# A change to a kernel

A Trainium2 kernel in raw Bass. Each change is traced through the code before it is run; then its result is given, and at the end why.

## The inputs

From the reference program:

~~~python
D_MODEL = 1024
BATCH = 1
SEQ = 512
DEPTH = 2
DEC_BATCH = 1
DEC_SEQ = 64
PAST_LEN = 256
CHUNK = 64
N_A = DEPTH // 2
N_B = DEPTH - N_A
A_HEADS = 16
Q_LORA = 384
KV_LORA = 256
NOPE_DIM = 64
ROPE_DIM = 32
V_DIM = 64
QK_DIM = NOPE_DIM + ROPE_DIM
ROPE_THETA = 10000.0
Q_BLOCK = 128
B_HEADS = 16
B_HEAD_DIM = D_MODEL // B_HEADS
LEFT_CHUNKS = 8
B_WINDOW = LEFT_CHUNKS * CHUNK
REL_CLIP = 128
P_HEADS = 8
N_KEYS = 128
N_EXPERTS = N_KEYS * N_KEYS
P_DKEY = 128
P_HALF = P_DKEY // 2
P_TOPK = 16
PEER_BLOCK = 128
NEG = -1e30
kernel_name = "yoco_mla_band_peer_stream_step"
_drawn_inputs = setup_inputs
def setup_inputs(seed: int = 0) -> dict:
    key = jax.random.key(seed)
    ks = iter(jax.random.split(key, 48))
    def nrm(shape, scale):
        return jax.random.normal(next(ks), shape, jnp.float32) * scale
    def gain(shape):
        return 1.0 + nrm(shape, 0.05)
    D = D_MODEL
    b_cache = min(B_WINDOW, PAST_LEN)
    return {
        "x_prompt": nrm((BATCH, SEQ, D), 1.0),
        "x_sample": nrm((DEC_BATCH, DEC_SEQ, D), 1.0),
        "c_prompt": nrm((BATCH, D), 1.0),
        "c_sample": nrm((DEC_BATCH, D), 1.0),
        "cache_a_ckv": nrm((N_A, DEC_BATCH, PAST_LEN, KV_LORA), 1.0),
        "cache_a_krope": nrm((N_A, DEC_BATCH, PAST_LEN, ROPE_DIM), 1.0),
        "cache_b_k": nrm((DEC_BATCH, b_cache, B_HEADS, B_HEAD_DIM), 1.0),
        "cache_b_v": nrm((DEC_BATCH, b_cache, B_HEADS, B_HEAD_DIM), 1.0),
        "ada_w": nrm((DEPTH, D, 6 * D), 0.5 * D ** -0.5),
        "ada_b": nrm((DEPTH, 6 * D), 0.02),
        "norm_mix_w": gain((DEPTH, D)),
        "norm_ffn_w": gain((DEPTH, D)),
        "a_w_in": nrm((N_A, D, Q_LORA + KV_LORA + ROPE_DIM), D ** -0.5),
        "a_q_lora_norm": gain((N_A, Q_LORA)),
        "a_kv_lora_norm": gain((N_A, KV_LORA)),
        "a_w_uq": nrm((N_A, Q_LORA, A_HEADS * QK_DIM), Q_LORA ** -0.5),
        "a_w_ukv": nrm((N_A, KV_LORA, A_HEADS * (NOPE_DIM + V_DIM)), KV_LORA ** -0.5),
        "a_q_norm": gain((N_A, QK_DIM)),
        "a_k_norm": gain((N_A, QK_DIM)),
        "a_w_o": nrm((N_A, A_HEADS * V_DIM, D), (A_HEADS * V_DIM) ** -0.5),
        "kv_ada_w": nrm((D, 2 * D), 0.5 * D ** -0.5),
        "kv_ada_b": nrm((2 * D,), 0.02),
        "kv_norm_w": gain((D,)),
        "b_w_kv": nrm((D, 2 * B_HEADS * B_HEAD_DIM), D ** -0.5),
        "b_k_norm": gain((B_HEAD_DIM,)),
        "b_w_q": nrm((N_B, D, B_HEADS * B_HEAD_DIM), D ** -0.5),
        "b_q_norm": gain((N_B, B_HEAD_DIM)),
        "b_rel_bias": nrm((N_B, B_HEADS, 2 * REL_CLIP + 1), 0.5),
        "b_w_o": nrm((N_B, B_HEADS * B_HEAD_DIM, D), (B_HEADS * B_HEAD_DIM) ** -0.5),
        "p_w_q": nrm((DEPTH, D, P_HEADS * P_DKEY), D ** -0.5),
        "p_subkeys": nrm((DEPTH, P_HEADS, 2, N_KEYS, P_HALF), P_HALF ** -0.5),
        "p_u": nrm((DEPTH, N_EXPERTS, D), D ** -0.5),
        "p_v": nrm((DEPTH, N_EXPERTS, D), P_HEADS ** -0.5),
    }
def setup_inputs(seed=0):
    import zlib
    import numpy as np
    out = dict(_drawn_inputs(seed))
    spreads = {}
    factors = {'cache_a_krope': 3.75,
     'norm_ffn_w': 2.802,
     'a_q_lora_norm': 8.0,
     'a_q_norm': 8.0,
     'a_k_norm': 8.0,
     'b_q_norm': 8.0,
     'b_rel_bias': 2.943}
    for name, (base, spread) in spreads.items():
        noise = np.random.default_rng([zlib.crc32(name.encode()), seed]).standard_normal(out[name].shape)
        drawn = base * np.exp(spread * noise) if base else spread * noise
        out[name] = __import__('jax').numpy.asarray(drawn.astype(out[name].dtype))
    for name, factor in factors.items():
        out[name] = (out[name] * factor).astype(out[name].dtype)
    return out
~~~

## The kernel

This version passes the check below. Parts that the changes do not touch are left out, as marked.

~~~python
from contextlib import ExitStack
import numpy as np
import concourse.bass as bass
from concourse import mybir
F32 = mybir.dt.float32
U32 = mybir.dt.uint32
ALU = mybir.AluOpType
ACT = mybir.ActivationFunctionType
AX = mybir.AxisListType
D = 1024
C = D // 128
SEQ = 512
DEC = 64
PAST = 256
CHUNK = 64
HEADS = 16
Q_LORA = 384
KV_LORA = 256
NOPE = 64
ROPE = 32
HALF = ROPE // 2
QK = NOPE + ROPE
VD = 64
LAT = Q_LORA + KV_LORA + ROPE
BD = 64
REL = 128
PH = 8
NKEYS = 128
TOPK = 16
NEG = -1e30
LOWEST = -3.0e38
AT_SQUARES, AT_NORM, AT_TURN, AT_GAIN = 6, 8, 10, 12
EPS = 1e-6
TILES = 5
PT = SEQ // 128
ROWS = [128] * PT + [DEC]
MODS = 14
ADA_BLOCK = 512
ADA_BLOCKS = MODS * D // ADA_BLOCK
ADA_GROUPS = ADA_BLOCKS // 4
EARLY = 3
LATE = EARLY + 2
RAMP = ["ll" + "AAAlAAlAAA" + "BBBBlBBlBB" + "lClClClClCl", "aal" * 8 + "aaaaa", "ssssLssLL",
        "ccpccpl" * 4 + "e" + "ccpccpl" * 3 + "cpcpl" + "cp" * 5 + "e" + "cp" * 3,
        "bddp" * 9 + "bbdd" * 6 + "t" + "rdrdr" + "d" * 13 + "rrr", "kdh" * 17 + "f" + "kdhkdhhh"]
U_SLOTS = 4
V_SLOTS = 8
STRIDE = 32
WINDOW = 64
EXPERTS = PH * TOPK
COLS = [EXPERTS] * PT + [EXPERTS // 2]
FIRST = 4
STRIP = 512
WIDE, NARROW = 4, 4
CANDIDATES = WIDE * TOPK + (TOPK - WIDE) * NARROW
ORDER = [PT] + list(range(PT))
# ... lines 57 to 62 stand in the diff
    return 0 if t < PT else 1
def build(nc, a, o):
    ctx = ExitStack()
    with ctx:
        def sb(name, n, parts=128, dt=F32):
            return ctx.enter_context(nc.sbuf_tensor(name, [parts, n], dt))
        sem_names = {}
        def sem(name):
            if name not in sem_names:
                sem_names[name] = ctx.enter_context(nc.semaphore(name))
            return sem_names[name]
        X = sb("X", TILES * D)
        G = sb("G", 2 * D)
        A = sb("A", 43936)
        ident = sb("ident", 128)
        eps = sb("eps", 1)
        rope = sb("rope", PT * ROPE)
        rows_r = sb("rows_r", Q_LORA + KV_LORA)
        qkw = sb("qkw", 2 * QK)
        modT = sb("modT", 2 * MODS * C)
        normw = sb("normw", 5 * C)
        gain = sb("gain", 2 * 5 * C)
        iota = sb("iota", TOPK)
        masks = sb("masks", 128 + CHUNK)
        stat = sb("stat", 112)
        cs = sb("cs", 32 * C)
        head_gain = sb("head_gain", 2)
        cT = sb("cT", 3 * 2 * C)
        P = ctx.enter_context(nc.psum_tensor("P", [128, 8, 512], F32))
        xt = [X[:, t * D:(t + 1) * D] for t in range(TILES)]
        G_mix, G_ffn = G[:, 0:D], G[:, D:2 * D]
        def chunks(at):
            return A[:, at:at + D].rearrange("p (c n) -> p c n", c=C)
        def matrix(at, n, c):
            return A[:, at:at + c * n].rearrange("p (c n) -> p c n", c=c)
        u_slot = [A[:, D * b:D * (b + 1)] for b in range(U_SLOTS)]
        v_slot = [A[:, D * b:D * (b + 1)] for b in range(U_SLOTS, U_SLOTS + V_SLOTS)]
        spread = A[:, 12288:14368]
        spread_at = A[:, 12288:14336].rearrange("p (i x) -> p i x", x=STRIDE)
        w_pq = matrix(14368, D, C)
        ringA = [A[:, 22560 + 1792 * b:24352 + 1792 * b] for b in range(2)]
        ringB = [A[:, 22560 + 1152 * b:23712 + 1152 * b] for b in range(2)]
        strips = [A[:, at:at + STRIP] for at in (24864, 24864 + STRIP, 38688, 38688 + STRIP)]
        probs = [A[:, 26144 + 512 * b:26656 + 512 * b] for b in range(2)]
        probT = [A[:, 27168 + 512 * b:27680 + 512 * b].rearrange("p (b n) -> p b n", n=128) for b in range(2)]
        turner = [A[:, 28192 + 128 * b:28320 + 128 * b] for b in range(2)]
        w_o = [A[:, 28448 + D * b:28448 + D * (b + 1)] for b in range(2)]
        oT = chunks(30496)
        qTp = oT
        xn = A[:, 31520:32544]
        hT = chunks(32544)
# ... lines 114 to 168 left out
        for stage in range(UNITS - 1):
            norms.append((f"ffn{(stage + 1) // TILES}", ORDER[(stage + 1) % TILES]))
            if MIDDLE <= stage < MIDDLE + TILES:
                norms.append(("mid", ORDER[stage - MIDDLE]))
        norm_at = {x: i for i, x in enumerate(norms)}
        NORM_BANK = {"ffn0": 0, "mid": 0, "ffn1": 0}
        KEYS_A = [("past", 0), ("past", 1), ("new", PT)] + [("new", t) for t in range(PT)]
# ... lines 176 to 183 left out
        for n in range(EARLY, len(KEYS_A)):
# ... lines 185 to 195 left out
            if ahead < TILES:
                uses += parts("latT", ahead, 2)
            uses += parts("keysT", n, 4)
        uses += parts("qT", TILES - 1, 4)
        banks, before = {}, {}
        for i, x in enumerate(uses):
            banks[x] = i % 6 if i < sample_uses else 6 + i % 2
            before[x] = [y for y in uses[:i] if banks[y] == banks[x]][-1:]
        def bank_of(*use):
            return banks[use]
        def emptied(kind, i, x):
            if kind == "xn":
                return ("half_modulated", i + 1) if x == 0 else ("hT_ready", norm_at["mix0", ORDER[i]] + 1)
            name, parts = {"keys": ("k_copied", 2), "values": ("v_copied", 2), "lat": ("lat_copied", 2), "latT": ("latents_copied", 2),
                           "q": ("q_copied", 4), "qT": ("qT_copied", 4), "keysT": ("keysT_copied", 4)}[kind]
            return name, parts * i + x + 1
        def scratch(name, *shape):
            return nc.dram_tensor(name, shape, F32).ap()
        mod_dram = scratch("mod_scratch", 2, MODS, D)
        qA_dram = scratch("qA_scratch", TILES, HEADS, QK, 128)
        kA_dram = [scratch("kAp_scratch", HEADS, QK, SEQ), scratch("kAs_scratch", HEADS, QK, PAST + DEC)]
        vA_dram = [scratch("vAp_scratch", C, 128, PT, 128), scratch("vAs_scratch", C, 128, 3, 128)]
        qB_dram = scratch("qB_scratch", TILES, C, 128, 128)
        kB_dram = [scratch("kBp_scratch", C, 128, SEQ), scratch("kBs_scratch", C, 128, DEC)]
        vB_dram = [scratch("vBp_scratch", C, 128, PT, 128), scratch("vBs_scratch", C, DEC, 128)]
        def unit(layer, k):
            return layer * TILES + k
        def place(u):
            return u // TILES, u % TILES
        def mods_of(lo, hi):
            if lo < 1:
                return first_mods
            if lo < EARLY:
                return early_mods[:, ADA_BLOCK * (lo - 1):ADA_BLOCK * (hi - 1)]
            if lo < LATE:
                return late_mods[:, ADA_BLOCK * (lo - EARLY):ADA_BLOCK * (hi - EARLY)]
            return early_mods[:, ADA_BLOCK * (lo - LATE):ADA_BLOCK * (hi - LATE)]
        def mods_bank(g):
            return 6 + g % 2 if g < LATE else g - 3
        def piece_slot(p):
            slots = [q % 3 if q < 9 else 1 + (q + 1) % 2 if q < 4 * LATE else 3 + q % 2 for q in range(p + 1)]
            return ada_w[slots[p]], f"ada_w{slots[p]}_loaded", 16 * slots.count(slots[p])
        def ada_b(lo, hi, q):
            return a["ada_b"].rearrange("(g q n) -> q g n", q=4, n=ADA_BLOCK)[q][lo:hi]
        def mod_rows(lo, hi, q):
            return mod_dram.rearrange("s j n -> s (j n)").rearrange("s (g q n) -> s q g n", q=4, n=ADA_BLOCK)[:, q, lo:hi, :]
        def piece_rows(p):
            g, c = p // 4, 2 * ADA_BLOCK * (p % 4)
            return a["ada_w"][4 * g:4 * g + 4].rearrange("b p n -> p b n")[:, :, c:c + 2 * ADA_BLOCK]
        def has_middle(stage):
# ... lines 246 to 255 stand in the diff
            return 1 if u >= ALONE else ROWS[ORDER[u % TILES]] // STRIDE
        def added_at(u, rows=0):
            return sum(ROWS[ORDER[i % TILES]] // together(i) for i in range(u)) + (rows // together(u) if rows else 0)
        def v_at(u):
            return sum(ROWS[ORDER[i % TILES]] for i in range(u))
        def row_slot(u, i):
            at = v_at(u) + i
            if u < UNITS - 1:
                return v_slot[at % V_SLOTS], f"v{at % V_SLOTS}_gathered", 16 * (at // V_SLOTS + 1)
            b, turn = i % (V_SLOTS + U_SLOTS), i // (V_SLOTS + U_SLOTS)
            if b < V_SLOTS:
                return v_slot[b], f"v{b}_gathered", 16 * (v_at(u) // V_SLOTS + turn + 1)
            return u_slot[b - V_SLOTS], f"u{b - V_SLOTS}_gathered", 16 * (u_at(UNITS) // U_SLOTS + turn + 1)
        def keys_loaded(pair):
            return 16 * sum(3 if p // C == 5 and ORDER[0] == PT else 2 for p in range(pair % 2, pair + 1, 2))
        def values_loaded(pair):
            return 16 * sum(1 if ORDER[p // C % TILES] < PT else 2 for p in range(pair % 2, pair + 1, 2))
        def keys_of(t):
            return 128 * (t + 1) if t < PT else PAST + DEC
        def blocks_of(t):
            n = keys_of(t)
            return [min(128, n - s) for s in range(0, n, 128)]
        class Chain:
            def __init__(self, eng, name):
                self.eng, self.sem, self.n = eng, sem(name), 0
            def __call__(self, ins):
                self.n += 1
                ins.then_inc(self.sem, 1)
                self.eng.wait_ge(self.sem, self.n)
        def pull(side, n=1):
            for _ in range(n):
                next(side, None)
        block = ctx.enter_context(nc.Block())
        @block.sync
        def _(sp):
            def load(dst, src, name, **kw):
                sp.dma_start(dst, src, **kw).then_inc(sem(name), 16)
            def rows_of(t):
                return slice(t * 128, (t + 1) * 128)
            def biases_of_mods(lo, hi, name):
                for q in range(4):
                    load(mods_of(lo, hi)[32 * q:32 * q + 2, :].rearrange("s (g n) -> s g n", n=ADA_BLOCK),
                         ada_b(lo, hi, q).partition_broadcast(2), name)
            def pass_mods(lo, hi, name):
                sp.wait_ge(sem("mods_summed"), hi)
                for q in range(4):
                    load(mod_rows(lo, hi, q), mods_of(lo, hi)[32 * q:32 * q + 2, :].rearrange("s (g n) -> s g n", n=ADA_BLOCK), f"{name}_stored")
                sp.wait_ge(sem(f"{name}_stored"), 16 * 4)
                for s in range(2):
                    load(modTv[:, s, 2 * lo:2 * hi, :], mod_dram[s, 2 * lo:2 * hi, :].rearrange("j (p c) -> p j c", c=C), f"{name}_loaded")
# ... lines 306 to 327 left out
            def attention(layer, k):
# ... lines 329 to 349 left out
                def values(g):
# ... lines 351 to 360 left out
                    elif t < PT:
# ... lines 362 to 391 left out
            def rows_of_selection():
                sp.wait_ge(sem("values_summed"), HEADS)
                for c in range(C):
                    if c == 3:
                        sp.wait_ge(sem("out_chunks"), C)
                    elif c >= 4:
# ... lines 398 to 440 left out
            for u in range(1, UNITS):
                layer, k = place(u)
# ... lines 443 to 463 left out
                elif u == 2:
                    projections_stored(len(KEYS_A))
                    sp.wait_ge(sem("lat_stored"), 32 * TILES)
                    sp.wait_ge(sem("q_turned"), 4 * TILES)
                    sp.wait_ge(sem("keys_turned"), 4 * len(KEYS_A))
# ... lines 469 to 480 left out
        def _(pe):
# ... lines 482 to 508 left out
            def block_rows(n):
                kind, k = KEYS_A[n]
# ... lines 511 to 529 left out
            def multiply_values(n, half):
# ... lines 531 to 533 left out
                ins.then_inc(sem("v_multiplied"), 1)
# ... lines 535 to 562 left out
            def multiply_queries(i, x):
# ... lines 564 to 569 left out
                ins.then_inc(sem("q_multiplied"), 1)
            def turn_heads(kind, x, rows, r, b, name):
                for h in range(4):
                    ins = pe.transpose(P[0:QK, b, h * 128:h * 128 + r], rows.rearrange("p (h e) -> p h e", h=HEADS)[0:r, 4 * x + h, :], ident[0:r, 0:r])
# ... lines 574 to 582 left out
            def project(n):
# ... lines 584 to 613 left out
                if n == len(KEYS_A) - 1:
# ... lines 615 to 711 left out
            def select(layer, k):
                t, u = ORDER[k], unit(layer, k)
                if u:
                    pe.wait_ge(sem("expertsT_ready"), u)
# ... lines 716 to 756 left out
            def turn_experts(layer, k):
                t, u = ORDER[k], unit(layer, k)
                pe.wait_ge(sem("experts_chosen"), 2 * u + 2)
                pe.wait_ge(sem("mixed"), min(u + 2, UNITS))
# ... lines 761 to 777 left out
            def add_values(layer, k, m):
# ... lines 779 to 782 left out
                for first in range(0, js, n):
                    for j in range(first, first + n):
                        _, name, count = row_slot(u, m * js + j)
                        pe.wait_ge(sem(name), count)
                    for b in range(2):
                        for j in range(first, first + n):
                            row, _, _ = row_slot(u, m * js + j)
                            w = STRIDE * ((m * js + j) % WINDOW) + STRIDE - 1 - m
                            ins = pe.matmul(Y[32 * j:32 * j + 32, b, :], spread[:, w:w + STRIDE], row[:, 512 * b:512 * b + 512],
# ... lines 792 to 819 left out
            def project_rest():
                for n in range(EARLY, len(KEYS_A)):
# ... lines 822 to 828 left out
            for part in RAMP:
                for x in part:
                    pull(steps.get(x, iter(())))
            pe.wait_ge(sem("qT_copied"), 4 * TILES)
            pe.wait_ge(sem("keysT_copied"), 4 * len(KEYS_A))
            for stage in range(UNITS + 1):
                ready = select(*place(stage + 1)) if stage + 1 < UNITS else iter(())
                between = middle(stage - MIDDLE) if has_middle(stage) else iter(())
                heads = attention(*place(stage + 2)) if stage + 2 < UNITS else iter(())
                if stage == 0:
                    continue
                if stage:
                    u = stage - 1
                    turn_weights(*place(u))
                    if u:
                        pe.wait_ge(sem("experts_added"), u)
                    for m in range(STRIDE):
                        add_values(*place(u), m)
                        if stage == 1 and m == 8:
                            turn_experts(0, 1)
                        if 8 <= m < 14 if stage == 1 else 1 <= m < 7:
                            pull(ready)
                        if m in (7, 14, 16):
                            pull(between)
                        elif 8 <= m < 14:
                            pull(between, 4)
                        pull(heads, pulls(stage, m))
                for left in (ready, between, heads):
                    for _ in left:
                        pass
                if stage + 1 < UNITS:
                    turn_experts(*place(stage + 1))
        @block.scalar
        def _(act):
# ... lines 863 to 882 left out
            def block(n):
                kind, k = KEYS_A[n]
                return (0, k) if kind == "new" and k < PT else (1, k if kind == "past" else 2)
            def block_rows(n):
                kind, k = KEYS_A[n]
# ... lines 888 to 904 left out
            def copy_values(n):
# ... lines 906 to 908 left out
                for half in range(2):
                    act.wait_ge(sem("v_multiplied"), 2 * n + half + 1)
# ... lines 911 to 962 left out
            def copy_latents(i):
                r = ROWS[ORDER[i]]
                if i >= 2:
                    act.wait_ge(sem("v_multiplied"), 2 * (i + 1))
                    act.wait_ge(sem("q_multiplied"), 4 * (i - 1))
# ... lines 968 to 971 left out
            def copy_raw_queries(i, x):
                r = ROWS[ORDER[i]]
                act.wait_ge(sem("q_multiplied"), 4 * i + x + 1)
# ... lines 975 to 1000 left out
            def project(n):
# ... lines 1002 to 1037 left out
                if n == len(KEYS_A) - 1:
# ... lines 1039 to 1100 left out
            def select(layer, k):
# ... lines 1102 to 1107 left out
                if u == 1:
                    act.wait_ge(sem("kA0_stored"), 16 * len(KEYS_A))
# ... lines 1110 to 1148 left out
            def place_row(u):
                act.wait_ge(sem("dots_done"), u_at(u))
                act.wait_ge(sem("mixed"), UNITS)
# ... lines 1152 to 1160 left out
                act.wait_ge(sem("bk_squares_summed"), i + 1)
                act.activation(stat[0:r, 48:64], stat[0:r, 32:48], ACT.Sqrt, scale=1.0 / BD, bias=eps[0:r, :]).then_inc(sem("bk_rms"), 1)
                act.wait_ge(sem("mid_chunks"), 3 * C * i + 2 * C)
                for b in range(2):
                    ins = act.copy(vst[0:r, 512 * b:512 * b + 512], P[0:r, 4 + b, :])
                ins.then_inc(sem("bv_copied"), 1)
            def middle_query_squares(i):
                r = ROWS[ORDER[i]]
                act.wait_ge(sem("mid_chunks"), 3 * C * i + 3 * C)
                for b in range(2):
                    ins = act.activation(xn[0:r, 512 * b:512 * b + 512], P[0:r, 2 + b, :], ACT.Square)
                ins.then_inc(sem("bq_squared"), 1)
                act.wait_ge(sem("bq_squares_summed"), i + 1)
                act.activation(stat[0:r, 80:96], stat[0:r, 64:80], ACT.Sqrt, scale=1.0 / BD, bias=eps[0:r, :]).then_inc(sem("bq_rms"), 1)
            def middle_turns(i):
                r = ROWS[ORDER[i]]
                act.wait_ge(sem("bk_turned"), i + 1)
                for b in range(2):
                    ins = act.copy(kTst[:, 4 * b:4 * b + 4, 0:r], P[:, b, :].rearrange("p (c n) -> p c n", c=4)[:, :, 0:r])
                ins.then_inc(sem("bkT_copied"), 1)
                act.wait_ge(sem("bq_turned"), i + 1)
                for b in range(2):
                    ins = act.copy(qTst[:, 4 * b:4 * b + 4, 0:r], P[:, 2 + b, :].rearrange("p (c n) -> p c n", c=4)[:, :, 0:r])
                ins.then_inc(sem("bqT_copied"), 1)
            def project_rest():
                for n in range(EARLY, len(KEYS_A)):
                    yield from project(n)
            def choose_exps(k):
                for group in range(2):
                    choose_exp(0, k, group)
                    yield
            steps = {"A": project(0), "B": project(1), "C": project_sample(), "L": latents_of_first_tile(), "a": attention(0, 0), "s": select(0, 0), "p": project_rest(), "e": choose_exps(0), "b": attention(0, 1),
                     "r": select(0, 1), "f": choose_exps(1), "h": attention(0, 2)}
            for part in RAMP:
                for x in part:
                    pull(steps.get(x, iter(())))
            for stage in range(1, UNITS):
                weigh(*place(stage - 1))
                if stage >= PLACED:
                    place_row(stage)
                if stage + 1 < UNITS:
                    chosen_unit = place(stage + 1)
                    heads = attention(*place(stage + 2)) if stage + 2 < UNITS else iter(())
                    if stage == 1:
                        choose_exp(0, 1, 1)
                    for _ in select(*chosen_unit):
                        pass
                    if has_middle(stage):
                        middle_keys(stage - MIDDLE)
                        middle_query_squares(stage - MIDDLE)
                        choose_exp(*chosen_unit, 0)
# ... lines 1212 to 1220 stand in the diff
            weigh(*place(UNITS - 1))
        @block.vector
        def _(dve):
            step = Chain(dve, "dve_steps")
            row_sum = stat[:, 96:112]
            def bc(ap, shape):
                return ap.to_broadcast(shape)
            def divide(kind, t):
                r, i = ROWS[t], norm_at[kind, t]
                dve.wait_ge(sem("rms_ready"), i + 1)
                step(dve.reciprocal(stat[0:r, 6:7], stat[0:r, 1:2]))
                dve.tensor_scalar(xn[0:r, :], xt[t][0:r, :], stat[0:r, 6:7], None, ALU.mult).then_inc(sem("xn_ready"), 1)
            def modulate(kind, t, dst):
                r, s, b0 = ROWS[t], seq_of(t), NORM_BANK[kind if kind in NORM_BANK else "mid"]
                for c in range(C):
                    ins = dve.tensor_scalar(dst[:, c, 0:r], P[:, b0 + c // 4, (c % 4) * 128:(c % 4) * 128 + r],
                                            gainv[:, s, NORM[kind], c:c + 1], modTv[:, s, SHIFT[kind], c:c + 1], ALU.mult, ALU.add)
                return ins
            def turned(kind, t):
                dve.wait_ge(sem("xn_turned"), norm_at[kind, t] + 1)
            def rotate(x, r, tile):
                x1, x2 = x[0:r, :, NOPE:NOPE + HALF], x[0:r, :, NOPE + HALF:QK]
                tab = rope[0:r, tile * ROPE:(tile + 1) * ROPE]
                cos, sin = (bc(tab[:, i * HALF:(i + 1) * HALF].unsqueeze(1), [r, HEADS, HALF]) for i in range(2))
                p = [T1[0:r, 1024 + 256 * i:1280 + 256 * i].rearrange("p (h e) -> p h e", h=HEADS) for i in range(4)]
                dve.tensor_tensor(p[0], x1, cos, ALU.mult)
                dve.tensor_tensor(p[1], x2, sin, ALU.mult)
                dve.tensor_tensor(p[2], x2, cos, ALU.mult)
                step(dve.tensor_tensor(p[3], x1, sin, ALU.mult))
                dve.tensor_tensor(x1, p[0], p[1], ALU.subtract)
                return dve.tensor_tensor(x2, p[2], p[3], ALU.add)
            dve.memset(eps[:, :], EPS).then_inc(sem("eps_ready"), 1)
            dve.wait_ge(sem("c_exp"), 1)
            step(dve.tensor_scalar(cT[:, 2 * C:4 * C], cT[:, 2 * C:4 * C], 1.0, None, ALU.add))
            step(dve.reciprocal(cT[:, 2 * C:4 * C], cT[:, 2 * C:4 * C]))
            dve.wait_ge(sem("cleared"), 1)
            dve.tensor_tensor(csT[:, :, 0:2], cT[:, 0:2 * C].rearrange("p (s c) -> p c s", s=2),
                              cT[:, 2 * C:4 * C].rearrange("p (s c) -> p c s", s=2), ALU.mult).then_inc(sem("c_ready"), 1)
            def sum_mods(g):
                if g < LATE:
                    dve.wait_ge(sem("biases_loaded"), 16 * 4 * (1 if g < 1 else 3))
                else:
                    dve.wait_ge(sem("last_biases_loaded"), 16 * 4)
                dve.wait_ge(sem("ada_used"), 4 * (g + 1))
                dve.tensor_tensor(mods_of(g, g + 1), P[:, mods_bank(g), :], mods_of(g, g + 1), ALU.add).then_inc(sem("mods_summed"), 1)
            def gains(kinds, name, turns=1):
                dve.wait_ge(sem(name), 16 * 2 * turns)
                for kind in kinds:
                    for s in range(2):
                        ins = dve.scalar_tensor_tensor(gainv[:, s, NORM[kind], :], modTv[:, s, SCALE[kind], :], 1.0, normv[:, NORM[kind], :], ALU.add, ALU.mult)
                return ins
            def sum_key_squares(n):
                kind, k = KEYS_A[n]
# ... lines 1274 to 1282 left out
            def norm_keys(n):
                kind, k = KEYS_A[n]
# ... lines 1285 to 1322 left out
            def project(n):
# ... lines 1324 to 1346 left out
                if n == len(KEYS_A) - 1:
# ... lines 1348 to 1365 left out
            def attention(layer, k):
# ... lines 1367 to 1394 left out
                for _ in range(3):
# ... lines 1396 to 1521 left out
            def list_rows(layer, k):
# ... lines 1523 to 1530 left out
                ins.then_inc(sem("expertsT_ready"), 1)
# ... lines 1532 to 1536 left out
            def spread_weights(layer, k):
                t, u = ORDER[k], unit(layer, k)
                dve.wait_ge(sem("weights_turned"), u + 1)
                if u == 0:
                    dve.wait_ge(sem("spread_zeroed"), 1)
# ... lines 1542 to 1585 left out
                if i == 0:
                    dve.wait_ge(sem("bqk_loaded"), 16)
                    step(dve.tensor_scalar(rows_r[:, 0:BD], rows_r[:, 0:BD], float(BD) ** -0.5, None, ALU.mult))
                divide("mid", t)
                yield
                turned("mid", t)
                dve.wait_ge(sem("key_scores_ready"), i + MIDDLE + 2)
                modulate("kv", t, h_kv)
                yield
                modulate("mix1", t, h_q).then_inc(sem("hT_ready"), 1)
                yield
                yield from head_norm(r, i, "bk", 0, 32, kn_b, rows_r[:, BD:2 * BD])
                yield from head_norm(r, i, "bq", 2, 64, qn_b, rows_r[:, 0:BD])
            def project_rest():
                for n in range(EARLY, len(KEYS_A)):
                    yield from project(n)
            def all_mods_summed():
                for p in range(4 * ADA_GROUPS):
                    if p % 4 == 3:
                        sum_mods(p // 4)
                    yield
            def rows_of_experts():
                list_rows(0, 0)
                yield
            def prepare_first():
                step(gains(("ffn0",), "mods1_loaded"))
                yield from prepare(0, 0)
            def first_dots():
                for j in range(COLS[ORDER[0]]):
                    dot(0, 0, j)
                    yield
            steps = {"l": all_mods_summed(), "A": project(0), "B": project(1), "C": project_sample(), "L": latents_of_first_tile(),
                     "a": attention(0, 0), "s": prepare_first(), "p": project_rest(), "c": choose(0, 0),
                     "b": attention(0, 1), "t": rows_of_experts(), "r": prepare(0, 1), "d": first_dots(), "k": choose(0, 1), "h": attention(0, 2)}
            for part in RAMP:
                for x in part:
                    pull(steps.get(x, iter(())))
            for stage in range(1, UNITS):
                layer, k = place(stage)
                ready = prepare(*place(stage + 1)) if stage + 1 < UNITS else iter(())
                between = middle(stage - MIDDLE) if has_middle(stage) else iter(())
                picks = choose(*place(stage + 1)) if stage + 1 < UNITS else iter(())
                heads = attention(*place(stage + 2)) if stage + 2 < UNITS else iter(())
                n, e = COLS[ORDER[k]], 0
                if stage == 2:
                    step(gains(("mix1", "ffn1", "kv"), "mods2_loaded", 2))
                for j in range(n):
                    dot(layer, k, j)
                    if j == (36 if stage == 1 else 0):
                        list_rows(layer, k)
                    if j == 0:
# ... lines 1637 to 1658 stand in the diff
            weigh(*place(UNITS - 1))
            spread_weights(*place(UNITS - 1))
            add_experts(*place(UNITS - 2))
            for piece in (2, 3):
                spread_piece(*place(UNITS - 1), piece)
            add_experts(*place(UNITS - 1))
        @block.gpsimd
        def _(pool):
            def gather_u(layer, k, j):
                u = unit(layer, k)
                at = u_at(u) + j
                if at >= U_SLOTS:
                    pool.wait_ge(sem("dots_done"), at - U_SLOTS + 1)
                table = a[f"uv{layer}"].rearrange("e (x n) -> (e x) n", x=2)
                pool.indirect_dma_start(u_slot[at % U_SLOTS], None, table,
                                        bass.IndirectOffsetOnAxis(ap=expert[u % 2][:, j:j + 1], axis=0)).then_inc(sem(f"u{at % U_SLOTS}_gathered"), 16)
            def gather_v(layer, k, i):
                t, u = ORDER[k], unit(layer, k)
                js = ROWS[t] // STRIDE
                n = STRIDE * (i % js) + i // js
                row, name, _ = row_slot(u, i)
                if u == UNITS - 1 and i >= V_SLOTS + U_SLOTS:
                    pool.wait_ge(sem("values_added"), added_at(u) + (i - V_SLOTS - U_SLOTS) // together(u) + 1)
                elif u == UNITS - 1 and i >= V_SLOTS:
                    pool.wait_ge(sem("dots_done"), u_at(u + 1))
                elif i >= V_SLOTS:
                    pool.wait_ge(sem("values_added"), added_at(u) + (i - V_SLOTS) // together(u) + 1)
                elif u:
                    before = ROWS[ORDER[(u - 1) % TILES]]
                    pool.wait_ge(sem("values_added"), added_at(u - 1) + (before + i - V_SLOTS) // together(u - 1) + 1)
                table = a[f"uv{layer}"].rearrange("e (x n) -> (e x) n", x=2)
                pool.indirect_dma_start(row, None, table,
                                        bass.IndirectOffsetOnAxis(ap=expertT[u % 3][:, n:n + 1], axis=0)).then_inc(sem(name), 16)
            pool.memset(csT, 0.0).then_inc(sem("cleared"), 1)
            pool.memset(first_mods, 0.0).then_inc(sem("cleared"), 1)
            pool.memset(early_mods, 0.0).then_inc(sem("cleared"), 1)
            pool.memset(late_mods, 0.0).then_inc(sem("cleared"), 1)
            def load(dst, src, name):
                pool.dma_start(dst, src).then_inc(sem(name), 16)
            def store_mods(lo, hi, name):
                pool.wait_ge(sem("mods_summed"), hi)
                for q in range(4):
                    load(mod_rows(lo, hi, q), mods_of(lo, hi)[32 * q:32 * q + 2, :].rearrange("s (g n) -> s g n", n=ADA_BLOCK), f"{name}_stored")
            def load_mods(lo, hi, name, turn=1):
                pool.wait_ge(sem(f"{name}_stored"), 16 * 4 * turn)
                for s in range(2):
                    load(modTv[:, s, 2 * lo:2 * hi, :], mod_dram[s, 2 * lo:2 * hi, :].rearrange("j (p c) -> p j c", c=C), f"{name}_loaded")
            def load_piece(p):
                slot, name, _ = piece_slot(p)
                load(slot, piece_rows(p), name)
            def store_latents(i):
                t = ORDER[i]
                r = ROWS[t]
                pool.wait_ge(sem("latents_normed"), i + 1)
                ckv, kr = (o["ckv_p"][128 * t:128 * t + 128, :], o["kr_p"][128 * t:128 * t + 128, :]) if t < PT else (o["ckv_s"], o["kr_s"])
                pool.dma_start(ckv, lat[0:r, Q_LORA:Q_LORA + KV_LORA]).then_inc(sem("lat_stored"), 16)
                pool.dma_start(kr, lat[0:r, 640:672]).then_inc(sem("lat_stored"), 16)
            for p in range(4 * LATE):
                if p == 4:
                    pool.wait_ge(sem("w_in_loaded"), 16)
                if p >= 3:
                    pool.wait_ge(sem("ada_used"), p - 2 if p < 9 else p - 1)
                if p == 12:
                    pool.wait_ge(sem("keys0_loaded"), keys_loaded(0))
                load_piece(p)
                if p == 13:
                    store_mods(1, EARLY, "mods1")
                elif p == 14:
                    load_mods(1, EARLY, "mods1")
                    load(G_mix, mod_dram[1, GATE["mix0"], :].partition_broadcast(128), "first_gate_loaded")
            store_latents(0)
            store_mods(EARLY, LATE, "mods2")
            load_mods(EARLY, LATE, "mods2")
            store_latents(1)
            pool.wait_ge(sem("mixed"), 1)
            for q in range(4):
                load(mods_of(LATE, ADA_GROUPS)[32 * q:32 * q + 2, :].rearrange("s (g n) -> s g n", n=ADA_BLOCK),
                     ada_b(LATE, ADA_GROUPS, q).partition_broadcast(2), "last_biases_loaded")
            pool.wait_ge(sem("key_scores_ready"), 1)
            for p in range(4 * LATE, 4 * ADA_GROUPS):
                if p >= 4 * LATE + 2:
                    pool.wait_ge(sem("ada_used"), p - 1)
                if p in (4 * LATE + 3, 4 * LATE + 7):
                    store_latents(p // 4 - LATE + 2)
                load_piece(p)
            store_mods(LATE, ADA_GROUPS, "mods2")
# ... lines 1745 to 1750 stand in the diff
                for j in range(max(us, vs)):
                    for i in range(us * j // max(us, vs), us * (j + 1) // max(us, vs)):
# ... lines 1753 to 1766 stand in the diff
    build(nc, ins, outs)
def kernel(x_prompt, x_sample, c_prompt, c_sample, cache_a_ckv, cache_a_krope, cache_b_k, cache_b_v,
           ada_w, ada_b, norm_mix_w, norm_ffn_w, a_w_in, a_q_lora_norm, a_kv_lora_norm, a_w_uq, a_w_ukv,
           a_q_norm, a_k_norm, a_w_o, kv_ada_w, kv_ada_b, kv_norm_w, b_w_kv, b_k_norm, b_w_q, b_q_norm,
           b_rel_bias, b_w_o, p_w_q, p_subkeys, p_u, p_v):
    import concourse.bacc as bacc
    from concourse.bass_utils import run_bass_kernel_spmd
    f = lambda x: np.ascontiguousarray(np.asarray(x))
    pos = np.arange(SEQ, dtype=np.float32)
    freqs = (np.float32(10000.0) ** (-np.arange(HALF, dtype=np.float32) / HALF)).astype(np.float32)
    ang = pos[:, None] * freqs[None, :]
    rope = np.concatenate([np.cos(ang), np.sin(ang)], axis=1).astype(np.float32)
    rope = rope.reshape(PT, 128, ROPE).transpose(1, 0, 2).reshape(128, PT * ROPE)
    masks = np.zeros((128, 128 + CHUNK), np.float32)
    masks[0, 0:CHUNK] = 1.0
    masks[0, 128:] = NEG
    ada = np.concatenate([f(ada_w)[0], f(ada_w)[1], f(kv_ada_w)], axis=1)
    ada = ada.reshape(128, C, ADA_BLOCKS, ADA_BLOCK).transpose(2, 0, 1, 3).reshape(ADA_BLOCKS, 128, C * ADA_BLOCK)
    ukv = f(a_w_ukv)[0].reshape(KV_LORA, HEADS, 2, 64).transpose(0, 2, 1, 3).reshape(KV_LORA, 2 * D)
    rel = f(b_rel_bias)[0]
    ext = np.concatenate([np.repeat(rel[:, 256:257], 384, axis=1), rel[:, 255:0:-1], rel[:, 0:1]], axis=1)
    strips = np.stack([ext[:, 127 - q:127 - q + STRIP] for q in range(128)], axis=1)
    strips[:, 0:CHUNK, STRIP - CHUNK:] = NEG
    arrays = {
        "xp": f(x_prompt)[0], "xs": f(x_sample)[0], "c": np.concatenate([f(c_prompt), f(c_sample)], axis=0),
        "ada_w": ada, "ada_b": np.concatenate([f(ada_b)[0], f(ada_b)[1], f(kv_ada_b)]),
        "norms": np.concatenate([f(norm_mix_w), f(norm_ffn_w), f(kv_norm_w)[None]], axis=0),
        "lora": np.concatenate([f(a_q_lora_norm)[0], f(a_kv_lora_norm)[0]]),
        "qkw": np.concatenate([f(a_q_norm)[0], f(a_k_norm)[0]]),
        "bqk": np.concatenate([f(b_q_norm)[0], f(b_k_norm)]),
        "w_in": f(a_w_in)[0], "w_uq": f(a_w_uq)[0], "w_ukv": ukv, "w_oA": f(a_w_o)[0],
        "past_ckvT": f(cache_a_ckv)[0, 0].T, "past_kr": f(cache_a_krope)[0, 0],
        "past_k": f(cache_b_k)[0].reshape(PAST, D), "past_v": f(cache_b_v)[0].reshape(PAST, D),
        "past_kT": f(cache_b_k)[0].reshape(PAST, D).T,
        "w_kv": f(b_w_kv), "w_q": f(b_w_q)[0], "w_oB": f(b_w_o)[0], "p_w_q": f(p_w_q),
        "bias_strips": strips,
        "skT": f(p_subkeys).transpose(0, 2, 4, 1, 3).reshape(2, 128, PH, NKEYS),
        "uv0": np.concatenate([f(p_u)[0], f(p_v)[0]], axis=1), "uv1": np.concatenate([f(p_u)[1], f(p_v)[1]], axis=1),
        "ident": np.eye(128, dtype=np.float32), "iota": np.tile(np.arange(TOPK, dtype=np.float32), (128, 1)),
        "rope": rope, "masks": masks,
    }
    arrays = {k: np.ascontiguousarray(v) for k, v in arrays.items()}
    shapes = {"y_p": (SEQ, D), "y_s": (DEC, D), "ckv_p": (SEQ, KV_LORA), "kr_p": (SEQ, ROPE), "bk_p": (SEQ, D), "bv_p": (SEQ, D),
              "ckv_s": (DEC, KV_LORA), "kr_s": (DEC, ROPE), "bk_s": (PAST, D), "bv_s": (PAST, D)}
    nc = bacc.Bacc("TRN2", target_bir_lowering=False, num_devices=1)
    program(nc, {k: v.shape for k, v in arrays.items()}, shapes)
    res = run_bass_kernel_spmd(nc, [{f"in_{k}": v for k, v in arrays.items()}], core_ids=[0]).results[0]
    g = {k: res[f"out_{k}"] for k in shapes}
    return (g["y_p"][None], g["y_s"][None], g["ckv_p"][None, None], g["kr_p"][None, None],
            g["bk_p"].reshape(1, SEQ, HEADS, BD), g["bv_p"].reshape(1, SEQ, HEADS, BD),
            g["ckv_s"][None, None], g["kr_s"][None, None],
            g["bk_s"].reshape(1, PAST, HEADS, BD), g["bv_s"].reshape(1, PAST, HEADS, BD))
~~~

## The check

Each version is built for the chip and then run in the instruction-level simulator with its race detector on. The run must end, and the outputs must be finite and agree with the reference within bounds. A version can fail by a data race, a semaphore race, a deadlock, NaN or inf, wrong values, a read of memory that it has not written, or a refusal by the build. The simulator fills memory that was never written with NaN and refuses most reads of bytes that still belong to an earlier tile.

## Change 1, to the kernel above

~~~diff
--- before.py
+++ after.py
@@ -57,6 +57,7 @@
 GATES = [0, 1, 1, 1, 1, 2, 3, 3, 3, 3]
 UNITS = 2 * TILES
 MIDDLE = 3
+LAG = 4
 PLACED = UNITS - 2
 ALONE = UNITS - 3
 def seq_of(t):
@@ -246,10 +247,10 @@
             return MIDDLE <= stage < MIDDLE + TILES
         def pulls(stage, m):
             if stage == 1:
-                return (m - 13) * 7 // 6 - (m - 14) * 7 // 6 if m >= 14 else 0
+                return (m - 13) * 20 // 16 - (m - 14) * 20 // 16 if m >= 14 else 0
             if not has_middle(stage):
                 return 1 if m >= 8 else 0
-            return (m - 17) * 3 // 2 - (m - 18) * 3 // 2 if m >= 18 else 0
+            return (m - 17) * 20 // 12 - (m - 18) * 20 // 12 if m >= 18 else 0
         def u_at(u):
             return sum(COLS[ORDER[i % TILES]] for i in range(u))
         def together(u):
@@ -1212,9 +1213,9 @@
                         middle_turns(stage - MIDDLE)
                         pull(heads, 12)
                     else:
-                        pull(heads, 8 if stage else 4)
+                        pull(heads, 7)
                         choose_exp(*chosen_unit, 0)
-                        pull(heads, 9 if stage else 7)
+                        pull(heads, 9)
                     choose_exp(*chosen_unit, 1)
                     for _ in heads:
                         pass
@@ -1637,22 +1638,22 @@
                         weigh(*place(stage - 1))
                     elif j == 2:
                         spread_weights(*place(stage - 1))
-                    elif j == 3 and stage >= 2:
+                    elif j == max(3, n * (LAG + 2) // EXPERTS) and stage >= 2:
                         add_experts(*place(stage - 2))
                     while e < EXPERTS * (j + 1) // n:
                         e += 1
                         if stage == 1 and 6 <= e < 25:
                             pull(steps["k"])
-                        if e in ((32, 38) if stage == 1 else (5, 9)):
+                        if e in ((32, 42) if stage == 1 else (5, 14)):
                             pull(ready)
-                        elif e in (24, 29, 32, 47, 51, 63, 66):
+                        elif e in (24, 38, 40, 51, 55, 67, 70):
                             pull(between)
                         elif e in (54, 88) and ROWS[ORDER[(stage - 1) % TILES]] == 128:
                             spread_piece(*place(stage - 1), 2 if e == 54 else 3)
                         if e >= 62 and e % 3 if stage == 1 else e > 30 and e % 12 in (0, 2, 5, 7, 10):
                             pull(picks)
-                        if e % 4 == 2 and e >= 6:
-                            pull(heads, pulls(stage, e // 4 - 1))
+                        if e % 4 == 2 and e >= 6 + LAG:
+                            pull(heads, pulls(stage, (e - LAG) // 4 - 1))
                 for left in (ready, between, picks, heads):
                     for _ in left:
                         pass
@@ -1745,6 +1746,17 @@
             store_latents(4)
             load_mods(LATE, ADA_GROUPS, "mods2", 2)
             pool.wait_ge(sem("latents_multiplied"), 2 * TILES)
+            def value_rows():
+                for u in range(UNITS):
+                    pool.wait_ge(sem("expertsT_ready"), u + 1)
+                    if u == 0:
+                        pool.wait_ge(sem("q_multiplied"), 4 * TILES)
+                        pool.wait_ge(sem("v_multiplied"), 2 * len(KEYS_A))
+                        pool.memset(spread, 0.0).then_inc(sem("spread_zeroed"), 1)
+                    for i in range(ROWS[ORDER[u % TILES]]):
+                        gather_v(*place(u), i)
+                        yield
+            rows, late = value_rows(), [0] * LAG
             for stage in range(UNITS + 1):
                 us = COLS[ORDER[stage % TILES]] if stage < UNITS else 0
                 vs = ROWS[ORDER[(stage - 1) % TILES]] if stage else 0
@@ -1753,14 +1765,10 @@
                         if i in (0, us // 2):
                             pool.wait_ge(sem("experts_chosen"), 2 * stage + (1 if i == 0 else 2))
                         gather_u(*place(stage), i)
-                    for i in range(vs * j // max(us, vs), vs * (j + 1) // max(us, vs)):
-                        if i == 0:
-                            pool.wait_ge(sem("expertsT_ready"), stage)
-                        if i == 0 and stage == 1:
-                            pool.wait_ge(sem("q_multiplied"), 4 * TILES)
-                            pool.wait_ge(sem("v_multiplied"), 2 * len(KEYS_A))
-                            pool.memset(spread, 0.0).then_inc(sem("spread_zeroed"), 1)
-                        gather_v(*place(stage - 1), i)
+                    late.append(vs * (j + 1) // max(us, vs) - vs * j // max(us, vs))
+                    pull(rows, late.pop(0))
+            for _ in rows:
+                pass
 def program(nc, ins, outs):
     ins = {k: nc.dram_tensor(f"in_{k}", v, F32, kind="ExternalInput").ap() for k, v in ins.items()}
     outs = {k: nc.dram_tensor(f"out_{k}", v, F32, kind="ExternalOutput").ap() for k, v in outs.items()}
~~~

### Trace

**Step 1. The diff by hunk.**
- `LAG = 4` is a new Python constant.
- `pulls`: new rates for the attention generators on PE and DVE, in stage 1 and in the middle stages 3 to 7.
- Scalar: head pulls around `choose_exp` go from 8/9 to 7/9 in stages without a middle.
- Vector: `add_experts` moves from j=3 to `max(3, n*6//128)`. `ready`, `between` and `heads` pulls move later in e.
- Pool: value gathers move into the generator `value_rows`, fed by `late`, four trips behind. Touched: `v*_gathered`, `u*_gathered`, `expertsT_ready`, `spread_zeroed`, `spread`, `expertT`.

**Step 2. Delay of the rows.** `late` starts as four zeros, and each trip appends a count and pops the oldest. Stage 0 has vs=0, so all its entries are zero. In stage 1 (us=128, vs=64) row i has its entry at j=2i+1 and is issued at j=2i+5. With vs=128 row i is issued at j=i+4, so rows 124..127 go out in trips 0..3 of the next stage. The last four counts are left to `for _ in rows`. The generator walks units and rows in the old order, so the slot, name and count from `row_slot` still match. `pull` and `place` belong to the enclosing build.

**Step 3. Does `spread_zeroed` come in time?** DVE waits for it in `spread_weights` at stage 1, j=2, with 64+3=67 dots done. The memset now runs at the first row, pool j=5, after `gather_u(5)`: at=69, wait `dots_done` 66. 67 suffices, so the pool reaches the memset. Its own waits concern the opening projections, and `expertsT_ready` 1 comes from `list_rows(0, 0)` in the opening.

**Step 4. `list_rows` at stage 1, j=36.** The `expertsT_ready` wait for the next unit needs PE's `turn_experts(0, 1)`, which follows `add_values` m=8. That reads rows 16 and 17. Row 17 goes out at j=39, after `gather_u(39)`: at=103, wait 100. DVE has completed 64+37=101. Row 17 also wants (17-8)//2+1 = 5 additions of unit 0, which PE has made. One trip to spare; no cycle.

**Step 5. Stage boundary.** DVE at stage s+1, j=0 needs the turned experts, which PE makes after m=31 of unit s-1. Rows 124..127 need pool trips 0..3. `gather_u(s+1, 3)` waits for `u_at(s+1)`, exactly all dots of stage s, and those are done. The first trip waits `experts_chosen` 2(s+1)+1. Does DVE choose before it needs PE beyond m=31? The leftover order is `(ready, between, picks, heads)`, so picks end before the remaining heads. In the dot loop the last head pull is at e=126, with m=(126-4)//4-1=29. PE m=29 needs row 119, issued at j=123, before dot 125. Stage 5 has us=64: `gather_u(5,0)` comes at j=1 and `gather_u(5,1)` at j=3, both on finished dots.

**Step 6. Head pulls in mid-stage.** DVE answers PE's m at e=4m+10, j=4m+9. PE's rows 4m..4m+3 are complete at pool j=4m+7. The earlier pair was 4m+5 against 4m+3, so the distance is kept. If PE halts after m, rows up to 4m+11 can still be issued, far enough for DVE to reach its pull. In stage 5 the DVE trip is 2m+4 with 2m+5 dots done, allowing `gather_u(2m+8)`, beyond the need.

**Step 7. Scalar order against picks.** In stage 2 the first DVE head after scalar's first block was the 9th at e=70; it is now the 8th at e=70. The first after the second block was the 18th at e=106; now the 17th at e=106. In the middle stages the 13th was at m=26, e=110; now (25-17)*20//12=13 at m=25, again e=110. In stage 1 the first block gives e=90 both ways. The second changes: the 18th at e=122 becomes the 17th at e=118. Can `choose_exp(…, 1)` still lack picks? Picks from 62 to 118 with e%3 nonzero number 57-19=38. RAMP has 19 "k" plus 19 stage-1 pulls, also 38, and unit 1's selection fits in them. `pull(picks)` precedes the head pull at that e. The bodies of `choose` and `choose_exp` are omitted; the counts are level.

**Step 8. `ready` and `between`.** PE's first select pull is at m=1, row 7 at pool j=11; DVE pulls the second prepare at e=14, j=13. In stage 1 it is m=8, row 17 at j=39, against e=42, j=41. Stage-1 scores end at m=13, row 27 at j=59, before e=62. In the other stages with 128 columns and 128 value rows the picks begin at e=31 with 31 dots done; the pool can reach j=34, row 30, and PE m=6 needs 27. Middle: m=7 needs row 31 at j=35, DVE e=38. Key chunks end at m=9, row 39 at j=43, before e=51. Query chunks end at m=13, row 55 at j=59, before e=67. If PE halts after m=8 for e=38 or 40, rows up to 43 remain issuable. Pieces at e=54 and 88 collide with no new number in the `elif` chain.

**Step 9. `add_experts` later.** For n=128 it stands at j=6, with unit s-2's last row issued at pool j=3. For n=64 it stays at j=3; dot 3's gather is at pool j=7, after those rows. PE holds the PSUM reuse with `pe.wait_ge(sem("experts_added"), u)`. Until then unit s-1 rows 0..7 fill the slots and row 8 waits at pool j=12, so dot 6 is served. The prepare step at e=5 now precedes the add in the 128-column stages. It belongs to unit s+1, while the add belongs to s-2, a different tile. The two bodies are left out; any shared scratch cannot be read.

**Step 10. Overwrites.** Does `spread_weights` at j=2 overwrite `spread` while PE still multiplies m=31? It waits `weights_turned` u+1, and PE turns weights after the previous value loop. The Trainium skill's TensorE page states that matmuls start and complete in program order, so the turn's increment follows those reads. `expertT[u % 3]`: unit s overwrites unit s-3, whose last rows were gathered at the start of stage s-1 and added by PE before the turn that `list_rows` waits for. V slots keep their `values_added` waits, and U slots keep `dots_done`.

**Step 11. End.** Stage 10 has us=0: unit 8's four rows go first without a gather wait, then unit 9. Its rows from 8 on wait `dots_done` for all, which DVE reaches independently. Rows 12 on wait for additions. DVE's closing `add_experts(UNITS-2)` follows unit 8's rows.

**Step 12. Weighing.** No cycle or unordered access appears. The riskiest new access is the late gather of rows 124..127, behind the next stage's dot gathers. `dots_done` at exactly `u_at(s+1)` for trip 3 and picks standing before heads close it. Residual risk lies in the omitted generator bodies and the level count in stage 1. The forecast is a pass.

Verdict before the run: it passes the check (chance of passing: 84 in 100).

### Result

The version passed the check. It also gave the right result on a Trainium2 chip.

## Why change 1 passed

A near version deadlocked:

~~~text
DeadlockException: Deadlock detected!
simulate(): machine quiescent with 9 timeline(s) still parked — deadlock:
  Core 0: PE waits for DVE, DVE waits for PL, PL waits for PE.
  Core 0: PE is stuck at I-5760 (EventSemaphore, just before kernel.py:792): experts_added (Sem145) is 3 and must be >= 4. DVE I-16164 (TensorTensor, kernel.py:1568) would add 1, but comes 4 instructions after I-16159, where DVE is stuck; 6 more instructions would add to it.
[cut]
~~~

From that version to this one:

~~~diff
--- before.py
+++ after.py
@@ -1639,5 +1639,5 @@
                     elif j == 2:
                         spread_weights(*place(stage - 1))
-                    elif j == LAG + 2 and stage >= 2:
+                    elif j == max(3, n * (LAG + 2) // EXPERTS) and stage >= 2:
                         add_experts(*place(stage - 2))
                     while e < EXPERTS * (j + 1) // n:
~~~

The place where the near version broke is stage 5, where DVE has 64 dots and the pool issues 128 value rows. PE waits for `experts_added` before it starts unit 4's rows. Row i now goes out at trip i+4, so row 8 comes at trip 12 and waits for unit 4's first `values_added`. `gather_u(i)` comes at trip 2i+1. Before the pool parks, only the gathers of dots 0 to 5 are out; dot 6's would come at trip 13. Since `dot(layer, k, j)` precedes the add, the add must stand at j ≤ 5.

`max(3, n * (LAG + 2) // EXPERTS)` gives 3 for n=64 (dot 3's gather is at trip 7) and 6 for n=128 (trip 6).

The near version's `j == LAG + 2` put the add behind dot 6 in stage 5 as well. Its message fits: PE needs `experts_added` 4 and sees 3, and DVE stands 4 instructions before the one that would add 1. The pool's wait is likely row 8's `values_added`; the message shows only that PL waits for PE. The deciding rule comes from the code: the pool and DVE follow fixed program order, so a wait must not stand ahead of what releases it.

The trace in hindsight. The forecast was right. Step 9 decided it: add at j=3 for n=64, dot 3's gather at trip 7, row 8's wait at trip 12, and dot 6 served for n=128. It did not spell out that j=6 would lock in stage 5. Step 12 called rows 124..127 the riskiest access, and by the trace's counts they have no trip to spare; the near version shows that the place in step 9, with two dots to spare here, needed the same care. Steps 7, 9 and 12 leaned on omitted bodies of `choose`, `choose_exp`, `prepare` and `add_experts`; the pass settles for this schedule that picks arrive in time and that no race appears from scratch shared with the earlier prepare step. The correct chip run adds one sound run, not a proof of every ordering.

To carry over. When a consumer's step is moved later in a loop whose producer interleaves two streams, recompute the latest safe index for each ratio of the streams. Here the add had to precede the first dot whose gather is queued behind a row that waits for PE, and only the 64-column stage had a limit below 6.
